# A change to a kernel

A Trainium2 kernel in Tile. Each change is traced through the code before it is run; then its result is given, and at the end why.

## The inputs

From the reference program:

~~~python
D_MODEL = 1024
BATCH = 1
SEQ = 2048
DEPTH = 1
CHUNK = 64
EPS = 1e-6
HEAD_DV = 64
MIX_W = D_MODEL
RET_W = MIX_W // 4
GLA_W = MIX_W // 4
HG_W = MIX_W - RET_W - GLA_W
RET_HEADS = RET_W // HEAD_DV
HG_HEADS = HG_W // HEAD_DV
GLA_HEADS = GLA_W // HEAD_DV
RET_DK = 64
HG_DK = 64
GLA_DK = HEAD_DV // 2
RET_KW = RET_HEADS * RET_DK
HG_FD = HG_HEADS * HG_DK
GLA_KW = GLA_HEADS * GLA_DK
GLA_RANK = 16
GLA_GATE_NORM = 16.0
ROPE_BASE = 10000.0
D_FF = 256 * ((8 * D_MODEL // 3 + 255) // 256)
CONV_W = 3
IN_SIZES = (RET_KW, RET_KW, RET_W, RET_W,
            HG_FD, HG_FD, HG_W, HG_W,
            GLA_KW, GLA_KW, GLA_W, GLA_W, GLA_RANK)
N_IN = sum(IN_SIZES)
kernel_name = "hybrid_ret_hgrn2_gla_convffn_adaln"
_drawn_inputs = setup_inputs
def setup_inputs(seed: int = 0) -> dict:
    key = jax.random.key(seed)
    ks = jax.random.split(key, 15)
    f32 = jnp.float32
    def nrm(k, shape, s):
        return jax.random.normal(k, shape, f32) * s
    return {
        "x": nrm(ks[0], (BATCH, SEQ, D_MODEL), 1.0),
        "c": nrm(ks[1], (BATCH, D_MODEL), 1.0),
        "w_in": nrm(ks[2], (DEPTH, D_MODEL, N_IN), D_MODEL ** -0.5),
        "w_gla_up": nrm(ks[3], (DEPTH, GLA_RANK, GLA_KW), GLA_RANK ** -0.5),
        "b_gla": nrm(ks[4], (DEPTH, GLA_KW), 0.01),
        "lb_logits": nrm(ks[5], (DEPTH, HG_FD), 0.5),
        "head_gain": 1.0 + nrm(ks[6], (DEPTH, MIX_W), 0.02),
        "w_out": nrm(ks[7], (DEPTH, MIX_W, D_MODEL), MIX_W ** -0.5),
        "w_ada": nrm(ks[8], (DEPTH, D_MODEL, 6 * D_MODEL), 0.5 * D_MODEL ** -0.5),
        "b_ada": nrm(ks[9], (DEPTH, 6 * D_MODEL), 0.01),
        "w_up": nrm(ks[10], (DEPTH, D_MODEL, 2 * D_FF), D_MODEL ** -0.5),
        "conv_w": nrm(ks[11], (DEPTH, CONV_W, 2 * D_FF), CONV_W ** -0.5),
        "conv_b": nrm(ks[12], (DEPTH, 2 * D_FF), 0.01),
        "w_down": nrm(ks[13], (DEPTH, D_FF, D_MODEL), D_FF ** -0.5),
        "final_gain": 1.0 + nrm(ks[14], (D_MODEL,), 0.02),
    }
def setup_inputs(seed=0):
    import zlib
    import numpy as np
    out = dict(_drawn_inputs(seed))
    spreads = {}
    factors = {'b_gla': 25.135,
     'head_gain': 71.122,
     'b_ada': 4.607,
     'conv_b': 106.994,
     'final_gain': 22.307}
    for name, (base, spread) in spreads.items():
        noise = np.random.default_rng([zlib.crc32(name.encode()), seed]).standard_normal(out[name].shape)
        drawn = base * np.exp(spread * noise) if base else spread * noise
        out[name] = __import__('jax').numpy.asarray(drawn.astype(out[name].dtype))
    for name, factor in factors.items():
        out[name] = (out[name] * factor).astype(out[name].dtype)
    return out
~~~

## The kernel

This version passes the check below. Parts that the changes do not touch are left out, as marked.

~~~python
import heapq
import math
from contextlib import ExitStack
import concourse.bass as bass
import concourse.tile as tile
from concourse import mybir
from concourse._compat import with_exitstack
F32 = mybir.dt.float32
F32R = mybir.dt.float32r
I32 = mybir.dt.int32
U32 = mybir.dt.uint32
AF = mybir.ActivationFunctionType
ALU = mybir.AluOpType
PSUM = bass.MemoryType.PSUM
P = 128
D = 1024
SEQ = 2048
KD = D // P
TB = 512
NB = SEQ // TB
NCH = TB // P
NCHUNK = SEQ // P
NTE, NTL = 6, 2
DFF = 2816
NF = DFF // P
EPS = 1e-6
FCH = [2] * 11
NSB = 2
SB = 2 * TB
ORDER = [("h", 0), ("g", 0), ("h", 1), ("h", 2), ("h", 3), ("r", 0), ("r", 1)]
KTILES = [t for kind, u in ORDER for t in {"h": [2 + u], "g": [6, 7], "r": [u]}[kind]]
V_BADA, V_BGLA, V_LB, V_HG, V_CW, V_CB, V_FG, NV = 0, 48, 49, 53, 61, 193, 237, 245
C_ID, C_CAUS, C_QD, C_KD, C_GC, C_ONE, C_SELH, C_SELG, NC_ = 0, 128, 256, 260, 264, 266, 267, 269, 273
MAGIC = float(0x5F3759DF)
NA4 = 8
NRAW = 2
# ... lines 37 to 43 stand in the diff
FIRST_GAP = 8.0
PAIR_GAP = (5.2, 6.4)
RIDE = (2.4, 7.4), (3.8, 9.0)
STAT_GAP, STAT_LAND, NORM_GAP = 2.4, 3.0, 2.0
class Clock:
    def __init__(self):
        self.t, self.n, self.due, self.line, self.busy = 0.0, 0, [], [], False
        self.riders = []
    def at(self, us, fn):
        heapq.heappush(self.due, (self.t + us, self.n, fn))
        self.n += 1
    def ride(self, fn, soon, late):
        ticket = [fn]
        def go():
            if ticket:
                ticket.pop()()
        self.at(soon, lambda: self.riders.append(go))
# ... lines 61 to 66 left out
        t, _, fn = heapq.heappop(self.due)
# ... lines 68 to 76 left out
    def chain(self, gen, us):
# ... lines 78 to 88 left out
        self.line.append((self.t + us, step))
        self._start()
    def _start(self):
        if not self.busy and self.line:
            self.busy = True
            t, step = self.line.pop(0)
            self.at(max(0.0, t - self.t), step)
@with_exitstack
def trunk(ctx, tc, xT, vecs, cvec, cst, rope, msk, wada, win, walow, wgla, wout, wup, wdown, out):
# ... lines 98 to 107 left out
    pu = mix.enter_context(tc.tile_pool(name="unit", bufs=2))
    p1 = mix.enter_context(tc.tile_pool(name="const1", bufs=1))
    pp = ctx.enter_context(tc.tile_pool(name="ps", bufs=1, space=PSUM))
# ... lines 111 to 116 left out
    def tiled(out, lhs, rhs, start=True, stop=True):
        for g in range(0, P, 32):
            T.matmul(out[g:g + 32], lhs[:, g:g + 32], rhs(g) if callable(rhs) else rhs, start=start, stop=stop)
    early_ps = acc_ps
    def late_ps(name):
        return pp.tile([P, 512], F32, tag="late", name=name, bufs=2)
# ... lines 123 to 128 left out
    V, S, G, T = nc.vector, nc.scalar, nc.gpsimd, nc.tensor
# ... lines 130 to 132 left out
    m_all = p1.tile([P, 112], U32, tag="msk", name="m_all")
# ... lines 134 to 139 left out
    def newton(x, y, n):
        V.tensor_scalar(y[:].bitcast(I32), x[:].bitcast(I32), -0.5, MAGIC, op0=ALU.mult, op1=ALU.add)
        a = small("nw", n)
        for _ in range(3):
            V.scalar_tensor_tensor(a[:], y[:], -0.5, y[:], op0=ALU.mult, op1=ALU.mult)
            V.tensor_tensor(a[:], a[:], x[:], op=ALU.mult)
            V.scalar_tensor_tensor(y[:], a[:], 1.5, y[:], op0=ALU.add, op1=ALU.mult)
    oml = p1.tile([P, 4], F32, tag="oml", name="oml")
    lb = p1.tile([P, 4], F32, tag="lb", name="lb")
# ... lines 149 to 156 left out
    V.tensor_scalar(oml[:], lb[:], -1.0, 1.0, op0=ALU.mult, op1=ALU.add)
# ... lines 158 to 162 left out
    for g in (1, 4):
        V.tensor_scalar(bada1[:, 8 * g:8 * g + 8], bada1[:, 8 * g:8 * g + 8], 1.0, None, op0=ALU.add)
# ... lines 165 to 168 left out
            raw = pw.tile([P, D], F32, tag="wraw", name=f"wada{m}", bufs=NRAW)
        nc.sync.dma_start(raw[:], wada[m])
        return raw
    def ada(m, raw=None):
        if raw is None:
            raw = ada_load(m, False)
        V.tensor_tensor_reduce(raw[:], raw[:], c_act[:], 1.0, bada1[:, m:m + 1], op0=ALU.mult, op1=ALU.add,
# ... lines 176 to 178 left out
    held = [1]
# ... lines 180 to 195 left out
    def ada_next():
        if loaded:
            pinned(lambda: ada(*loaded.pop()))
        m = later.pop(0) if later else None
        if m is not None:
            raw = p1.tile([P, D], F32, tag="wada", name=f"wada{m}", bufs=1)
            nc.sync.dma_start(raw[:], wada[m])
            loaded.append((m, raw))
    def piece(src, name, key, both=False, ahead=50, tags=(("whi", 3), ("wlo", 3))):
        ada_next()
        with tc.high_priority(offset=ahead):
# ... lines 207 to 211 left out
            raw = pw.tile([P, 1024], F32, tag="wraw", name="r" + name, bufs=NRAW)
            nc.sync.dma_start(raw[:], src)
            S.copy(hi[:], raw[:])
# ... lines 215 to 222 left out
    def split3(ps, lhs, rhs, first, last, more=False):
        T.matmul(ps, lhs[0], rhs[0], start=first, stop=False, skip_group_check=more)
        T.matmul(ps, lhs[0], rhs[1], start=False, stop=False, skip_group_check=more)
        T.matmul(ps, lhs[1], rhs[0], start=False, stop=last, skip_group_check=more)
    h = [None] * KD
    HALVES = [slice(0, TB // 2), slice(TB // 2, TB)]
    ready = {}
    def cf_gemm(name, i, parts=(slice(0, TB),)):
        if name in ready:
            return ready.pop(name)
        hi, lo = piece(win[i], name, f"i{i}")
        ps = acc_ps("ps" + name)
        for ts in parts:
            for k in range(KD):
                sl = slice(k * P, (k + 1) * P)
                split3(ps[:, ts], (hi[:, sl], lo[:, sl]), (h[k][:, 0, ts], h[k][:, 1, ts]), k == 0, k == KD - 1)
                adv(3 * M512)
        return ps
    def tf_gemm(name, i):
        if name in ready:
            return ready.pop(name)
        pss = [acc_ps(f"ps{name}_{j}") for j in range(NCH // 2)]
        for half in range(2):
            hi, lo = piece(win[i + half], f"{name}_{half}", f"i{i + half}")
            for c in range(NCH):
                o = pss[c // 2][:, (c % 2) * 256:(c % 2) * 256 + 256]
                for kk in range(4):
                    k = half * 4 + kk
                    sl = slice(kk * 256, (kk + 1) * 256)
                    cs = slice(c * P, (c + 1) * P)
                    split3(o, (h[k][:, 0, cs], h[k][:, 1, cs]), (hi[:, sl], lo[:, sl]),
                           k == 0 and c % 2 == 0, k == KD - 1 and c % 2 == 1)
                    if kk % 2:
                        adv(6 * M256)
        return pss
    def tf512(name, i):
        pss = [acc_ps(f"ps{name}_{c}") for c in range(NCH)]
        for q4 in range(4):
# ... lines 261 to 263 left out
            with tc.high_priority(offset=50):
                raw = pw.tile([P, 2, 512], F32, tag="wraw", name=f"r{name}_{q4}", bufs=NRAW)
                nc.sync.dma_start(raw[:], src)
                hi = pw.tile([P, 2, 512], F32R, tag="whi", name=f"h{name}_{q4}")
                lo = pw.tile([P, 2, 512], F32R, tag="wlo", name=f"l{name}_{q4}")
                S.copy(hi[:], raw[:])
# ... lines 270 to 276 left out
            for c in range(NCH):
                cs = slice(c * P, (c + 1) * P)
                for kk in range(2):
                    k = half * 4 + sub * 2 + kk
                    sl = slice(kk * 256, (kk + 1) * 256)
                    split3(pss[c][:].rearrange("p (a n) -> p a n", a=2), (h[k][:, 0, cs], h[k][:, 1, cs]),
                           (hi[:, :, sl], lo[:, :, sl]), k == 0, k == KD - 1)
                    adv(3 * M512)
        return pss
    def rstd(acc, name, bc, then, bank=None, gap=4.5):
        bank = bank or late_ps
        def first():
            p = bank("ss" + name)
            for c in range(NCH):
                tiled(p[:, c:c + 1], acc[:, c * P:(c + 1) * P], ones)
            x, r = small("ms" + name, NCH), small("rs" + name, NCH)
            with tc.high_priority(offset=CHAIN):
                V.tensor_scalar(x[:], p[:, 0:NCH], 1.0 / D, EPS, op0=ALU.mult, op1=ALU.add)
                newton(x, r, NCH)
            clock.at(gap, lambda: second(r))
        def second(r):
            p = bank("bc" + name)
            for c in range(NCH):
                T.matmul(p[:, c * P:(c + 1) * P], r[:, c:c + 1].to_broadcast([P, P]), ident, start=True, stop=True)
            S.copy(bc, p[:])
            then()
        return first
    def sumsq(acc, x, k, name, sl=slice(0, TB), first=None, room=None):
        if k == 0 if first is None else first:
            S.activation(acc[:, sl], x[:, sl], AF.Square)
        else:
            sq = (room or late)(f"sq{name}{k}")
            S.activation(sq[:, sl], x[:, sl], AF.Square)
            V.tensor_tensor(acc[:, sl], acc[:, sl], sq[:, sl], op=ALU.add)
# ... lines 311 to 317 left out
    def low(t, k):
        V.scalar_tensor_tensor(h[k][:, 1, :], t, SH1[:, k:k + 1], h[k][:, 0, :], op0=ALU.add, op1=ALU.subtract)
# ... lines 320 to 324 left out
            pair[0] = px.tile([P, SB], F32, tag="xy", name=name, bufs=4)
# ... lines 326 to 329 left out
    def keep_going(bank, n):
        for _ in range(n):
            T.matmul(bank[:, 0:256], ident, c_all[:, 0:256], start=True, stop=True, skip_group_check=True)
    def startup():
        x, W, pending = [], {}, []
        for k in range(KD):
            x.append(x_tile(f"x0_{k}", k))
            nc.sync.dma_start(x[k], xT[0, :, k, :])
        raws = {}
        def weight(name, i):
            if name in "fq":
                raw = pw.tile([P, 1024], F32, tag="wraw", name="r" + name, bufs=NRAW)
            else:
                raw = p1.tile([P, 1024], F32, tag="qbd", name="r" + name, bufs=3)
# ... lines 344 to 348 left out
            W[name] = [*t, raw, i]
        def cast(name):
            S.copy(W[name][0][:], W[name][2][:])
        def low_part(name):
            hi, lo, raw, i = W[name]
            V.tensor_tensor(lo[:], raw[:], hi[:], op=ALU.subtract)
        halves = {}
        def low_sum(name, j):
            hi, lo, raw, i = W[name]
            sl = slice(j * 512, (j + 1) * 512)
            ps = halves[name, j] = lev_ps(f"low{name}{j}")
            T.matmul(ps[:], ident, raw[:, sl], start=True, stop=False)
            T.matmul(ps[:], minus[:], hi[:, sl], start=False, stop=True)
        def low_out(name, j):
            S.copy(W[name][1][:, j * 512:(j + 1) * 512], halves.pop((name, j))[:])
        def cond(m):
            ada(m, raws.pop(m))
# ... lines 366 to 375 left out
        pc_ = late_ps("ct")
        T.transpose(pc_[:, 0:KD], c_row[:], ident[0:KD, 0:KD])
        cs, cc = small("csig", KD), small("ccol", KD)
        S.activation(cs[:], pc_[:, 0:KD], AF.Sigmoid)
        V.tensor_tensor(cc[:], pc_[:, 0:KD], cs[:], op=ALU.mult)
        cb = [lev_ps(f"cb{j}") for j in range(2)]
        for k in range(KD):
            T.matmul(cb[k // 4][:, (k % 4) * P:(k % 4 + 1) * P], cc[:, k:k + 1].to_broadcast([P, P]), ident, start=True, stop=True)
# ... lines 384 to 387 left out
        for j in range(2):
            S.copy(c_act[:, j * 512:(j + 1) * 512], cb[j][:])
        S.mul(minus[:], ident, -1.0)
        cond(8)
        ps = late_ps("ssn1_0")
        for c in range(NCH):
            T.matmul(ps[:, c:c + 1], acc[:, c * P:(c + 1) * P], ones, start=True, stop=True)
        ms, r = small("msn1_0", NCH), small("rsn1_0", NCH)
        V.tensor_scalar(ms[:], ps[:, 0:NCH], 1.0 / D, EPS, op0=ALU.mult, op1=ALU.add)
# ... lines 397 to 400 left out
        ps = late_ps("bcn1_0")
        for c in range(NCH):
            T.matmul(ps[:, c * P:(c + 1) * P], r[:, c:c + 1].to_broadcast([P, P]), ident, start=True, stop=True)
# ... lines 404 to 407 left out
        S.copy(bc[:], ps[:])
        pf, pq = acc_ps("pshfh0_0"), acc_ps("pshqh0_0")
        pv = [acc_ps(f"psvgh0_0_{j}") for j in range(NCH // 2)]
        def put(kind, k, w):
            two = (0, 1) if w == 0 else (0,)
            if kind in "fq":
                sl = slice(k * P, (k + 1) * P)
                for p in two:
                    T.matmul((pf if kind == "f" else pq)[:], W[kind][w][:, sl], h[k][:, p, :],
                             start=k == 0 and w == 0 and p == 0, stop=k == KD - 1 and w == 1, skip_group_check=True)
            else:
                sl = slice((k % 4) * 256, (k % 4 + 1) * 256)
                for c in range(NCH):
                    for p in two:
                        T.matmul(pv[c // 2][:, (c % 2) * 256:(c % 2) * 256 + 256], h[k][:, p, c * P:(c + 1) * P],
                                 W[f"v{k // 4}"][w][:, sl], start=k == 0 and w == 0 and p == 0 and c % 2 == 0,
# ... lines 424 to 433 left out
        for k, (ld, first, then, wl, wc) in enumerate(plan):
# ... lines 435 to 439 left out
            if k == 0:
# ... lines 441 to 445 left out
                parts[1].add("q")
            for name in wc:
                cast(name)
                parts[0].add(name)
# ... lines 450 to 454 left out
            if wl:
                low_part(wl)
                parts[1].add(wl)
# ... lines 458 to 461 left out
        return W
    def norm1_stat(b):
        acc = new_acc(f"n1_{b}")
        xr, sq = {}, {}
        def part(k):
            if k > 1 and k - 2 in sq:
                pinned(lambda: V.tensor_tensor(acc[:], acc[:], sq[k - 2][:], op=ALU.add))
# ... lines 469 to 479 left out
        clock.ride(rstd(acc, f"n1_{b}", bc1[b][:], lambda: done.add(("n1", b)), gap=14.0), 30.0, 34.0)
    def norm1_h(b):
        clock.until(lambda: ("n1", b) in done)
        for k in range(KD):
            t = tmp(f"xn{b}_{k}")
            nc.sync.dma_start(t[:], xT[b, :, k, :])
            scaled(t[:], bc1[b][:], k)
            high(t[:], k, f"{b}_")
            low(t[:], k)
    def new_qbd(name, n=64):
        q = p1.tile([P, 2, TB], F32, tag="qbd", name="qb" + name, bufs=3)
        for r0 in range(0, P, n):
            G.memset(q[r0:r0 + n, 1 - r0 // n % 2, :], 0.0)
        return q
# ... lines 494 to 502 stand in the diff
    def tok_evac(vsg, pss):
        v, sg = vsg
        for j, ps in enumerate(pss):
            p3 = ps[:].rearrange("p (c n) -> p c n", n=256)
            c2 = slice(2 * j, 2 * j + 2)
            S.copy(v[:, c2, :], p3[:, :, 0:P])
            S.activation(sg[:, c2, :], p3[:, :, P:256], AF.Sigmoid)
            marked(V.tensor_tensor(sg[:, c2, :], sg[:, c2, :], p3[:, :, P:256], op=ALU.mult))
    def tok_evac4(vsg, pss, at):
        v, sg = vsg
        for c, ps in enumerate(pss):
            gate = ps[:, at + P:at + 256]
            S.copy(v[:, c, :], ps[:, at:at + P])
            S.activation(sg[:, c, :], gate, AF.Sigmoid)
            marked(V.tensor_tensor(sg[:, c, :], sg[:, c, :], gate, op=ALU.mult))
    def post(o, sg, name):
# ... lines 519 to 521 left out
        ms = small("oms" + name)
        V.tensor_reduce(ms[:], sq[:].rearrange("p (a e) -> p a e", e=64), axis=mybir.AxisListType.X, op=ALU.add)
        V.tensor_scalar(ms[:], ms[:], 1.0 / 64, EPS, op0=ALU.mult, op1=ALU.add)
        rs = small("ors" + name)
        newton(ms, rs, 8)
        V.tensor_tensor(o8, o8, rs[:].unsqueeze(2).to_broadcast([P, 8, 64]), op=ALU.mult)
        marked(V.tensor_tensor(o[:], o[:], sg[:], op=ALU.mult))
    def transposed(b, pos, o, name):
        ps = late_ps("oT" + name)
        for c in range(NCH):
            T.transpose(ps[:, c * P:(c + 1) * P], o[:, c, :], ident)
        oT = pa.tile([P, 2, TB], F32R, tag="a4k", name="oT" + name)
        g = vec[:, V_HG + pos:V_HG + pos + 1]
        with tc.high_priority(offset=CHAIN):
# ... lines 536 to 571 stand in the diff
        cur, tree = f[:], []
        for s in LEVELS:
            ev = cur.rearrange("p (n t) -> p n t", t=2)
            tree.append(ev)
            nn = TB // (2 * s)
            cur = e[:, EOFF[2 * s]:EOFF[2 * s] + nn]
            V.tensor_tensor(cur, ev[:, :, 0], ev[:, :, 1], op=ALU.mult)
        return tree, cur
    def gated(name, b, ui, pos, kq, q, decay, subs, qk, sel):
        Sst = states[ui]
        tree, cur = decay
        two = len(subs) > 1
        parts = [slice(0, 64), slice(64, P)] if two else [slice(0, P)]
        attns, nears = [], []
        yield from room(len(subs))
        for i, _ in enumerate(subs):
            at = pa.tile([P, 8 * P], F32, tag="a4k", name=f"at{name}_{i}")
            G.memset(at[:], 0.0)
            attns.append(at)
            near = pu.tile([P, 8, 32], F32, tag="rope" if i else "near", name=f"near{name}_{i}", bufs=1)
            G.memset(near[:], 0.0)
            nears.append(near)
        nh = 2 * len(subs)
        def faded(li):
# ... lines 596 to 599 left out
            def of_q():
                return V.tensor_tensor(qv, qv, ev[:, :, 0:1].unsqueeze(1).to_broadcast([P, 2, nn, s]), op=ALU.mult)
            def of_k():
                return V.tensor_tensor(kv, kv, ev[:, :, 1:2].to_broadcast([P, nn, s]), op=ALU.mult)
# ... lines 604 to 606 left out
        def ahead(li):
            s = LEVELS[li]
            S.copy(qc[:].rearrange("p h (n s) -> p h n s", s=s),
                   q[:].rearrange("p h (n t s) -> p h n t s", t=2, s=s)[:, :, :, 1, :])
            S.copy(kc_[:], kq[:])
        def level(li, first):
# ... lines 613 to 615 left out
            for c in range(NCH):
                for k0 in [g for g in range(0, P, 32) if g % w < max(s, 32)]:
                    r0 = k0 // w * w
                    at = c * P + r0
                    n, p0 = (c, k0) if s <= 16 else (c // 2, k0 + s * (c % 2))
                    for ps, rs in zip(pss, parts):
                        if first:
                            rhs = qc[rs, :, at // 2:(at + w) // 2].rearrange("p h (n s) -> p h n s", s=s)
                        else:
                            rhs = q[rs, :, at:at + w].rearrange("p h (n t s) -> p h n t s", t=2, s=s)[:, :, :, 1, :]
                        T.matmul(ps[p0:p0 + 32, o + n * w:o + (n + 1) * w].rearrange("p (h n s) -> p h n s", h=2, s=s),
                                 (kc_ if first else kq)[rs, c * P + k0:c * P + k0 + 32], rhs, start=True, stop=True)
        def laid(li, first):
# ... lines 629 to 631 left out
            cols = slice(o, o + (128 if s < 64 else 256))
            for ps, at, near in zip(pss, attns, nears):
                if s <= 16:
                    mk = m_all[:, 16 * li:16 * li + 16].rearrange("p (n s) -> p n s", s=s)
                    V.copy_predicated(near[:].rearrange("p a (n t s) -> p a n t s", t=2, s=s)[:, :, :, 1, :],
                                      mk.unsqueeze(1).to_broadcast([P, 8, 16 // s, s]),
                                      ps[:, cols].rearrange("p (a n s) -> p a n s", a=8, s=s))
                else:
                    for r0 in range(0, P, w):
                        for odd in range(2):
                            p0 = r0 + s * odd
                            S.copy(at[r0:r0 + s, :].rearrange("p (c o h n) -> p c o h n", c=2, o=2, h=2)[:, :, odd, :, r0 + s:r0 + w],
                                   ps[p0:p0 + s, cols].rearrange("p (c h n) -> p c h n", c=2, h=2))
                if s == 16:
                    for r0 in range(0, P, 32):
                        S.copy(at[r0:r0 + 32, :].rearrange("p (a n) -> p a n", a=8)[:, :, r0:r0 + 32],
                               near[r0:r0 + 32])
# ... lines 649 to 652 left out
        for li in range(0, 8, 2):
            pss = [lev_ps(f"lv{name}_{li}") for _ in parts]
            pair_ = li < 6
            if li == 0:
                dots = late_ps("dt" + name)
                for c in range(NCH):
                    tiled(dots[:, c * nh:(c + 1) * nh], qk[:, c * P:(c + 1) * P], sel)
# ... lines 660 to 664 left out
            with tc.high_priority(offset=CHAIN):
# ... lines 666 to 668 left out
                if li == 0:
                    pairs = dots[:, 0:NCH * nh].rearrange("p (a n) -> p a n", n=len(subs))
                    for i, near in enumerate(nears):
                        V.copy_predicated(near[:], m_all[:, 80:112].unsqueeze(1).to_broadcast([P, 8, 32]),
                                          pairs[:, :, i:i + 1].to_broadcast([P, 8, 32]))
                laid(li, pair_)
                if pair_:
                    laid(li + 1, False)
                if li < 4:
                    faded(li + 2)
            adv((2 if pair_ else 1) * ML)
            if li:
                clock.pick()
            if li == 4:
                yield None
            if pair_:
                yield PAIR_GAP[two]
        yield 4.0
        ps = late_ps("kT" + name)
        for c in range(NCH):
            T.transpose(ps[:, c * P:(c + 1) * P], kq[:, c * P:(c + 1) * P], ident)
# ... lines 690 to 698 stand in the diff
        for c in range(NCH):
# ... lines 700 to 706 stand in the diff
        for i, (rows, v, sg) in enumerate(subs):
            if i:
# ... lines 709 to 718 stand in the diff
        held[0] -= len(subs)
        for i, o in enumerate(os):
            yield POST_GAP if i == 0 else 3.0
            yield from room(1)
            transposed(b, pos + i, o, f"{name}_{i}")
            adv(MT)
    def unit_h(b, u, pos):
        nm = f"h{b}_{u}"
        kq = pu.tile([P, TB], F32, tag="k", name="k" + nm, bufs=3)
        f = pu.tile([P, TB], F32, tag="f", name="f" + nm, bufs=3)
        e = pu.tile([P, TB], F32, tag="e", name="e" + nm)
        ps = cf_gemm("hf" + nm, 4 * u + 1)
        sf, sn = tmp("sf" + nm), tmp("sn" + nm)
        S.activation(sf[:], ps[:], AF.Sigmoid)
        S.activation(sn[:], ps[:], AF.Sigmoid, scale=-1.0)
        V.tensor_scalar(f[:], sf[:], oml[:, u:u + 1], lb[:, u:u + 1], op0=ALU.mult, op1=ALU.add)
        S.activation(kq[:], sn[:], AF.Copy, scale=oml[:, u:u + 1])
        ps = cf_gemm("hq" + nm, 4 * u)
# ... lines 737 to 744 left out
        for hh, (r0, r1) in enumerate(rows):
            S.copy(q[r0:r1, hh, :], sq[r0:r1, :])
        decay = decays(f, e)
        subs = [(rows, *tok_tiles(nm))]
        clock.chain(gated(nm, b, u, pos, kq, q, decay, subs, qk, selh), 7.5 if b == u == 0 else 4.5)
        tok_evac(subs[0][1:], tf_gemm("vg" + nm, 4 * u + 2))
    alow = p1.tile([P, KD, 32], F32R, tag="alow", name="alow")
    gup = p1.tile([32, P], F32, tag="gup", name="gup")
    def gla_weights():
        raw = pt.tile([P, KD, 16], F32, tag="te", name="alraw", bufs=NTE)
        nc.sync.dma_start(raw[:], walow)
        last = [S.copy(alow[:, :, 0:16], raw[:]).ins,
# ... lines 757 to 759 left out
        return last
    def unit_g(b, pos):
        nm = f"g{b}"
        kq = pu.tile([P, TB], F32, tag="k", name="k" + nm, bufs=3)
        f = pu.tile([P, TB], F32, tag="f", name="f" + nm, bufs=3)
        e = pu.tile([P, TB], F32, tag="e", name="e" + nm)
        ps = acc_ps("al" + nm)
        for k in range(KD):
            T.matmul(ps[0:32, :], alow[:, k, :], h[k][:, 0, :], start=(k == 0), stop=False)
            T.matmul(ps[0:32, :], alow[:, k, :], h[k][:, 1, :], start=False, stop=(k == KD - 1))
            adv(2 * M512)
        al = tmp("al" + nm, (32, TB))
        S.copy(al[:], ps[0:32, :])
        ps = cf_gemm("ak" + nm, 17)
        S.mul(kq[:], ps[:], 32.0 ** -0.5)
        ps = cf_gemm("aq" + nm, 16)
        qs = tmp("q" + nm)
        S.copy(qs[:], ps[:])
        ps = early_ps("z" + nm)
        T.matmul(ps[:], gup[:], al[:], start=True, stop=True)
        adv(4 * M512)
# ... lines 781 to 783 left out
        S.activation(t[:], t[:], AF.Exp, scale=-1.0)
        S.activation(t[:], t[:], AF.Ln, bias=ones)
        V.scalar_tensor_tensor(t[:], z[:], 0.0, t[:], op0=ALU.min, op1=ALU.subtract)
        S.activation(f[:], t[:], AF.Exp, scale=1.0 / 16)
# ... lines 788 to 790 left out
        decay = decays(f, e)
        subs = []
        q = new_qbd(nm, 32)
        for i in range(2):
            rows = [(32 * i, 32 * i + 32), (64 + 32 * i, 96 + 32 * i)]
            for r0, r1 in rows:
                S.copy(q[r0:r1, i, :], qs[r0:r1, :])
            subs.append((rows, *tok_tiles(f"{nm}_{i}")))
        clock.chain(gated(nm, b, 4, pos, kq, q, decay, subs, qk, selg), 12.5)
        pss = tf512(f"vg{nm}", 18)
        for i in range(2):
            tok_evac4(subs[i][1:], pss, 256 * i)
    rots = {}
    def unit_r(b, r, pos):
        nm = f"r{b}_{r}"
        if r == 0:
            rots[b] = pu.tile([P, NCH, 2, 32], F32, tag="rope", name="rope" + nm, bufs=1)
            nc.sync.dma_start(rots[b][:], rope[b])
        cos, sin = (rots[b][:, :, i, :] for i in range(2))
        kk = pu.tile([P, NCH, P], F32, tag="kk", name="kk" + nm)
        kc = pu.tile([P, TB], F32, tag="k", name="kc" + nm, bufs=3)
        q = p1.tile([P, 2, TB], F32, tag="qbd", name="q" + nm, bufs=3)
        vsg = tok_tiles(nm)
        pss = tf512("qkvg" + nm, 22 + 4 * r)
        a, bb = ([tmp(f"{n}{i}{nm}") for i in range(2)] for n in ("ra", "rb"))
        for c, ps in enumerate(pss):
            S.copy(a[0][:, c * P:(c + 1) * P], ps[:, 0:P])
            S.copy(a[1][:, c * P:(c + 1) * P], ps[:, P:256])
        tok_evac4(vsg, pss, 256)
        s4 = sin.unsqueeze(2).to_broadcast([P, NCH, 2, 32])
        for x, y in zip(a, bb):
# ... lines 822 to 826 left out
            V.tensor_tensor(x8, x8, cos.unsqueeze(2).to_broadcast([P, NCH, 4, 32]), op=ALU.mult)
            V.tensor_tensor(x4[:, :, :, 0, :], x4[:, :, :, 0, :], y4[:, :, :, 0, :], op=ALU.subtract)
            V.tensor_tensor(x4[:, :, :, 1, :], x4[:, :, :, 1, :], y4[:, :, :, 1, :], op=ALU.add)
        kd = c_all[:, C_KD + 2 * r:C_KD + 2 * r + 2]
        V.tensor_tensor(kk[:].rearrange("p c (h n) -> p c h n", n=64),
                        a[1][:].rearrange("p (c h n) -> p c h n", c=NCH, n=64),
                        kd.unsqueeze(1).unsqueeze(3).to_broadcast([P, NCH, 2, 64]), op=ALU.mult)
        clock.chain(retention(nm, b, r, pos, a[0], kk, kc, q, vsg), 14.5 if b < 3 else 11.0)
    def retention(nm, b, r, pos, a, kk, kc, q, vsg):
        v, sg = vsg
        Sst = states[5 + r]
        gc = c_all[:, C_GC + r:C_GC + r + 1]
        qps, kps = lev_ps("qT" + nm), lev_ps("kT" + nm)
        for c in range(NCH):
            T.transpose(qps[:, c * P:(c + 1) * P], a[:, c * P:(c + 1) * P], ident)
        for c in range(NCH):
            T.transpose(kps[:, c * P:(c + 1) * P], kk[:, c, :], ident)
        qn = pu.tile([P, TB], F32, tag="f", name="qn" + nm, bufs=3)
        with tc.high_priority(offset=CHAIN):
            S.copy(kc[:], kps[:])
            S.copy(q[:, 0, :], qps[:])
            S.activation(qn[:], qps[:], AF.Copy, scale=gc)
        ps = late_ps("u" + nm)
# ... lines 850 to 856 stand in the diff
        at = pa.tile([P, 8 * P], F32, tag="a4k", name="at" + nm)
        pss = [lev_ps(f"sc{nm}_{hh}") for hh in range(2)]
        for c in range(NCH):
            for g in range(0, P, 32):
                for ps, r0 in zip(pss, (0, 64)):
                    T.matmul(ps[g:g + 32, c * P:(c + 1) * P], kc[r0:r0 + 64, c * P + g:c * P + g + 32],
                             q[r0:r0 + 64, 0, c * P:(c + 1) * P], start=True, stop=True)
        with tc.high_priority(offset=CHAIN):
            for hh, ps in enumerate(pss):
                V.tensor_tensor(at[:].rearrange("p (c h n) -> p c h n", c=NCH, h=2)[:, :, hh, :],
                                ps[:].rearrange("p (c n) -> p c n", n=P),
# ... lines 868 to 880 stand in the diff
        adv(MO)
        yield None
        yield POST_GAP
        yield from room(1)
        transposed(b, pos, o, nm)
        adv(MT)
    x1 = [None] * KD
    x1d = {(b, m): pdr.tile([P, TB], F32, tag=f"x1d{b}_{m}", name=f"x1d{b}_{m}") for b in range(NB) for m in range(KD)}
    h2d = {(b, m): pdr.tile([P, TB], F32, tag=f"h2d{b}_{m}", name=f"h2d{b}_{m}") for b in range(NB) for m in range(KD)}
    gs = {(s, i, k): pdr.tile([P, TB], F32, tag=f"gs{s}_{i}_{k}", name=f"gs{s}_{i}_{k}")
          for s in range(NSB) for i in range(1, 8) for k in range(NF // 2)}
    sums = {}
    def new_sums(key):
        n = f"sums{key[0]}{key[1]}"
        sums[key] = pdr.tile([P, 4, 512], F32, tag=n, name=n)
        return sums[key]
    def weight_sums(kind, n):
        src = wdown if kind == "d" else wup
        all_done()
        t1, t2, t3 = (px.tile([P, SB], F32, tag="xy", name=f"ws{kind}{n}_{i}", bufs=4) for i in range(3))
# ... lines 901 to 904 left out
        def add():
            V.tensor_tensor(s1, a21, a22, op=ALU.add)
# ... lines 907 to 913 left out
        in_turn(add, rest)
    waiting = []
    def in_turn(*steps):
        waiting.extend(steps)
        def go():
            if waiting:
                pinned(waiting.pop(0))
        for i, _ in enumerate(steps):
            clock.at(LAND + 2.0 * i, go)
    def all_done():
        while waiting:
            waiting.pop(0)()
# ... lines 926 to 929 left out
    def out_part(b, half, wp, ps, m, ks):
        ops = oTs[b][4 * half:4 * half + 4]
        for k in ks:
            ws = slice(k * 256 + (m % 2) * P, k * 256 + (m % 2) * P + P)
            split3(ps[:], (wp[0][:, ws], wp[1][:, ws]), (ops[k][:, 0, :], ops[k][:, 1, :]), k == 0, k == 3, True)
            adv(3 * M512)
    def out_begin(b, half, i):
        wp = out_piece(b, half, i)
        pss = [acc_ps(f"y{b}_{half}_{m}") for m in (2 * i, 2 * i + 1)]
        for m, ps in zip((2 * i, 2 * i + 1), pss):
            out_part(b, half, wp, ps, m, range(3))
        return wp, pss
    def out_half(b, half, acc=None, after_pieces=None, begun=(), own=None):
        all_done()
        for i in range(4):
            wp, pss = begun[i] if i < len(begun) else (out_piece(b, half, i), None)
            if i == 3 and after_pieces:
                after_pieces()
            for m in (2 * i, 2 * i + 1):
# ... lines 949 to 951 left out
                ps = pss[m % 2] if pss else acc_ps(f"y{b}_{half}_{m}")
                out_part(b, half, wp, ps, m, range(3, 4) if pss else range(4))
                with tc.high_priority(offset=HOT):
                    marked(V.scalar_tensor_tensor(x1[m], ps[:], G1[:, m:m + 1], x1[m], op0=ALU.mult, op1=ALU.add))
# ... lines 956 to 960 left out
    def out_finish(b, after_pieces=None, begun=(), own=None):
# ... lines 962 to 965 left out
        def part(m):
# ... lines 967 to 971 left out
            if m == KD - 1:
                done.add(("n2", b))
# ... lines 974 to 981 left out
        clock.at(6.0, rstd(acc, f"n2_{b}", bc[:], then if b else lambda: put_off.append(then), gap=8.0 if b < NB - 1 else 10.0))
# ... lines 983 to 986 left out
    def hc_tile(name):
        pool, tag, bufs, whole = hc_room.pop(0)
# ... lines 989 to 994 left out
        tag, bufs = take("w4", W4)
# ... lines 996 to 1000 left out
    def split(src, hi, lo):
        S.copy(hi, src)
        marked(V.tensor_tensor(lo, src, hi, op=ALU.subtract))
# ... lines 1004 to 1015 left out
    def product(ps, A, B, i, first):
        for k in range(4):
            sl = slice(k * P, (k + 1) * P)
            split3(ps[:], (A[i][0][:, sl], A[i][1][:, sl]), B[i, k],
                   first and k == 0, k == 3, not first)
            adv(3 * M512)
    made = {}
    def early_sums(k):
        all_done()
        t1, t2 = (px.tile([P, SB], F32, tag="xy", name=f"es{k}_{i}", bufs=4) for i in range(2))
        b11, b12, b21, b22 = t1[:, 0:TB], t1[:, TB:SB], t2[:, 0:TB], t2[:, TB:SB]
        for dst, src in ((b11, h2d[0, k]), (b12, h2d[1, k]), (b22, h2d[1, k + 4]), (b21, h2d[0, k + 4])):
            nc.sync.dma_start(dst, src[:])
# ... lines 1029 to 1031 left out
        t3 = px.tile([P, SB], F32, tag="xy", name=f"es{k}_2", bufs=4)
# ... lines 1033 to 1038 left out
        def two():
# ... lines 1040 to 1043 left out
        in_turn(one, two)
    def load_made(i, tile):
        r = []
        for k in range(4):
            x = tile(f"hm{i}_{k}")
            G.dma_start(x[:], made[i, k][:])
            r.append(x)
        return r
    def split_made(B, i, raw):
        for k, x in enumerate(raw):
# ... lines 1054 to 1058 left out
    with tc.manual_schedule(engines={DVE, ACT, SP}):
        W0 = startup()
        last = gla_weights()
        masks = msk[:, 0:320].rearrange("p (l n) -> p l n", n=64)
        first = list(last)
        for g in range(4):
            rs = slice(32 * g, 32 * g + 32)
            first.append(nc.sync.dma_start(m_all[rs, 0:80].rearrange("p (l n) -> p l n", n=16), masks[rs, :, 16 * g:16 * g + 16]).ins)
            first.append(nc.sync.dma_start(m_all[rs, 80:112].bitcast(F32), cst[rs, C_ID + 32 * g:C_ID + 32 * g + 32]).ins)
# ... lines 1068 to 1073 left out
    for b in range(NB):
# ... lines 1075 to 1079 left out
        for i, (kind, u) in enumerate(ORDER):
# ... lines 1081 to 1084 left out
            if b and i:
                job = []
                if b == NB - 1 and 2 <= i <= 5:
                    job.append(lambda k=i - 2: early_sums(k))
                n = {1: [0, 0, 0, 0, 2, 2, 2], 2: [0, 1, 2, 2, 2, 2, 2], 3: [0, 0, 1, 1, 1, 1, 1]}[b][i]
                job += [lambda: weight_sums(*jobs.pop(0))] * n
                for n, fn in enumerate(job):
# ... lines 1092 to 1096 left out
            if b == 1 and i == 3:
# ... lines 1098 to 1100 left out
                put_off.pop()()
# ... lines 1102 to 1110 left out
    with tc.high_priority(offset=300):
        A = {}
        for i in range(2):
            r = tmp(f"r0{i}_0_0")
            nc.sync.dma_start(r[:], wup[0][:, 512 * i:512 * i + 512])
            up_op(A, 0, 0, i + 1, r[:])
    begun = late_ps("X0_0"), lev_ps("Y0_0")
    for i, ps in zip((1, 2), begun):
# ... lines 1119 to 1124 left out
    with tc.high_priority(offset=100):
        out_begun.append(out_begin(NB - 1, 1, 1))
# ... lines 1127 to 1177 left out
    def up_weights(s, f, A=None):
        nm = f"{s}_{f}"
# ... lines 1180 to 1197 left out
        V.tensor_tensor(s1[:], rg[0], rg[1], op=ALU.add)
# ... lines 1199 to 1206 left out
        for j, t in enumerate((s1, s2, s3, s4)):
            nc.sync.dma_start(d[:, j, :], t[:])
        return A
    def conv(s, u, t, y):
        cw = vec2[:, 3 * t:3 * t + 3]
        S.activation(y[:], u[:, 2:SB + 2], AF.Identity, bias=vec2[:, V_CB - V_CW + t:V_CB - V_CW + t + 1], scale=cw[:, 2:3])
        V.scalar_tensor_tensor(y[:], u[:, 1:SB + 1], cw[:, 1:2], y[:], op0=ALU.mult, op1=ALU.add)
        V.scalar_tensor_tensor(y[:], u[:, 0:SB], cw[:, 0:1], y[:], op0=ALU.mult, op1=ALU.add)
        if s < NSB - 1:
            G.tensor_copy(halo[:, t, :], u[:, SB:SB + 2])
    even = [None]
    def up_second(st):
        s, f, A, B, X, Z, u2, uv, ug = st
        nm = f"{s}_{f}"
        product(X, A, B, 4, False)
        with tc.high_priority(offset=HOT):
            S.copy(ug[:, 2:514], X[:])
        product(Z, A, B, 3, False)
        with tc.high_priority(offset=HOT):
            V.tensor_tensor(uv[:, 514:SB + 2], Z[:], u2[:], op=ALU.add)
        yv = px.tile([P, SB], F32, tag="xy", name="yv" + nm, bufs=4)
        conv(s, uv, f, yv)
        yg = px.tile([P, SB], F32, tag="xy", name="yg" + nm, bufs=4)
# ... lines 1230 to 1243 left out
        for i, dst, x, z in ((5, a0, b0, a0), (7, b0, b, b0), (6, b, b, a0), (4, a, a, b)):
            V.tensor_tensor(dst, x, z, op=ALU.subtract)
            nc.sync.dma_start(gs[s, i, k][:], dst)
    def up_first(s, f, A, B, before, begun=None):
        nm = f"{s}_{f}"
        X, Y = begun or ((late_ps if s and not f else acc_ps)("X" + nm), lev_ps("Y" + nm))
# ... lines 1250 to 1282 left out
        before = None
# ... lines 1284 to 1307 left out
    def down_norm(s, h, y, acc, bc, bank=None):
        b = 2 * s + h
        order = [6, 7, 0, 1, 2, 3, 4, 5] if h == 0 else range(KD)
        def scale(m):
# ... lines 1312 to 1333 left out
    def last_product(s, y, acc):
# ... lines 1335 to 1342 left out
        def add(bank, p, cols, last=False):
# ... lines 1344 to 1356 left out
        def norm(t, p, sq, banks):
# ... lines 1358 to 1367 left out
            def scale(m, bc):
# ... lines 1369 to 1466 left out
    for _ in ahead:
# ... lines 1468 to 1472 left out
def _constants(np):
# ... lines 1474 to 1480 left out
    rope = np.stack([tab(np.cos(ang)), tab(np.sin(ang))], 3)
# ... lines 1482 to 1485 left out
    gc = np.exp(lg * P)
# ... lines 1487 to 1492 left out
    for n, r0 in enumerate((0, 64, 32, 96)):
# ... lines 1494 to 1501 left out
def _pack(np, a):
# ... lines 1503 to 1532 left out
    col = lambda v: v.reshape(-1, P).T
# ... lines 1534 to 1537 left out
    cst, rope, msk = _constants(np)
# ... lines 1539 to 1563 left out
~~~

## The check

Each version is built for the chip and then run in the instruction-level simulator with its race detector on. The run must end, and the outputs must be finite and agree with the reference within bounds. A version can fail by a data race, a semaphore race, a deadlock, NaN or inf, wrong values, a read of memory that it has not written, or a refusal by the build. The simulator fills memory that was never written with NaN and refuses most reads of bytes that still belong to an earlier tile. Tile gives a tile its slot at its first write; tiles of one tag take their slots in the order in which the code first writes them, while other ready work may be reordered; a deadlock over slots is found when the kernel is built. The race detector takes semaphore waits and drains, with what follows from them, as order. Queue order serves between TensorE's matmuls and transposes, except in the row-tile case below; on another engine it does not order a compute instruction's write after an earlier compute instruction's read, whatever the distance. It also counts as data races, when nothing orders them, two engines on one PSUM bank and 32-partition quadrant, reads included; two matmuls from different row tiles of one tiling mode into one bank and quadrant; and two Pool instructions in which different Q7 cores both read or both write the same 16 partitions, the cores being counted from each operand's start partition. A wait on an engine's compute instruction covers its earlier compute instructions. Most reads of SBUF or PSUM bytes last written under another tensor's name are refused, padding included.

## Change 1, to the kernel above

~~~diff
--- before.py
+++ after.py
@@ -37,7 +37,7 @@
 HOT = 600
 CHAIN = 400
 AFTER = 200
-M512, M256, MF, ML, MT, MO, MS = 0.227, 0.12, 0.224, 0.5, 0.44, 1.7, 0.85
+M512, M256, MF, ML, MT, MO, MS = 0.227, 0.12, 0.224, 0.5, 0.44, 1.3, 0.85
 LEVEL_GAP = (3.2, 4.2)
 POST_GAP = 21.0
 LAND = 7.5
@@ -494,9 +494,6 @@
     states = [p1.tile([P, 64], F32, tag=f"S{i}", name=f"S{i}") for i in range(7)]
     qc = p1.tile([P, 2, TB // 2], F32, tag="qc", name="qc")
     kc_ = p1.tile([P, TB], F32, tag="kc", name="kc")
-    wide = [p1.tile([P, NCH, P], F32, tag=f"W{i}", name=f"W{i}") for i in range(3)]
-    for st in wide:
-        G.memset(st[:], 0.0)
     def tok_tiles(name):
         return (pu.tile([P, NCH, P], F32, tag="v", name="v" + name, bufs=3),
                 pu.tile([P, NCH, P], F32, tag="sg", name="sg" + name, bufs=3))
@@ -536,36 +533,33 @@
             S.activation(oT[:, 0, :], ps[:], AF.Copy, scale=g)
             V.scalar_tensor_tensor(oT[:, 1, :], ps[:], g, oT[:, 0, :], op0=ALU.mult, op1=ALU.subtract)
         oTs[b][pos] = oT
-    def attn_out(name, b, attn, v, qn, W):
-        ps = late_ps("o" + name)
+    def attn_out(name, b, attn, v, ql, Sc):
+        pss = [late_ps(f"o{name}_{hh}") for hh in range(2)]
         for c in range(NCH):
-            oc = ps[:, c * P:(c + 1) * P]
             inter = not (b == 0 and c == 0)
+            cs = slice(c * 64, c * 64 + 64)
             if inter:
-                tiled(oc, qn[:, c * P:(c + 1) * P], W[:, c, :], stop=False)
-            for hh in range(2):
+                for hh, ps in enumerate(pss):
+                    for g in range(0, P, 32):
+                        T.matmul(ps[g:g + 32, cs], ql(hh)[:, c * P + g:c * P + g + 32], Sc[hh * 64:hh * 64 + 64, c, :],
+                                 start=True, stop=False)
+            for hh, ps in enumerate(pss):
                 at, col = attn[hh]
-                tiled(oc[:, hh * 64:hh * 64 + 64], at[:, (c * 2 + col) * P:(c * 2 + col + 1) * P],
-                      v[:, c, hh * 64:hh * 64 + 64], start=not inter, stop=hh == 1 or not inter)
-        return ps
+                tiled(ps[:, cs], at[:, (c * 2 + col) * P:(c * 2 + col + 1) * P],
+                      v[:, c, hh * 64:hh * 64 + 64], start=not inter)
+        return pss
     def carry(b, Sst, ps, decay):
-        W = wide.pop(0)
-        wide.append(W)
-        at = pu.tile([P, NCH - 1, 64], F32, tag="Sc", name="Sc", bufs=2)
-        halves = slice(0, 64), slice(64, P)
+        Sc = pu.tile([P, NCH, 64], F32, tag="Sc", name="Sc", bufs=2)
         if b:
-            for rs in halves:
-                S.copy(W[rs, 0, rs], Sst[rs, :])
+            S.copy(Sc[:, 0, :], Sst[:])
         for c in range(NCH):
             last = c == NCH - 1
-            dst, u = Sst[:] if last else at[:, c, :], ps[:, c * 64:c * 64 + 64]
+            dst, u = Sst[:] if last else Sc[:, c + 1, :], ps[:, c * 64:c * 64 + 64]
             if b == 0 and c == 0:
                 V.tensor_copy(dst, u)
             elif not last or b < NB - 1:
-                V.scalar_tensor_tensor(dst, at[:, c - 1, :] if c else Sst[:], decay(c), u, op0=ALU.mult, op1=ALU.add)
-        for rs in halves:
-            S.copy(W[rs, 1:NCH, rs], at[rs, :, :])
-        return W
+                V.scalar_tensor_tensor(dst, Sc[:, c, :] if c else Sst[:], decay(c), u, op0=ALU.mult, op1=ALU.add)
+        return Sc
     LEVELS = [1, 2, 4, 8, 16, 32, 64]
     EOFF = {2: 0, 4: 256, 8: 384, 16: 448, 32: 480, 64: 496, 128: 504}
     def decays(f, e):
@@ -690,9 +684,6 @@
         kT = pu.tile([P, NCH, P], F32, tag="kT", name="kT" + name, bufs=1)
         with tc.high_priority(offset=CHAIN):
             S.copy(kT[:].rearrange("p c n -> p (c n)"), ps[:])
-            if not two:
-                r0, r1 = subs[0][0][1]
-                S.copy(q[r0:r1, 0, :], q[r0:r1, 1, :])
         adv(MT)
         yield RIDE[0]
         ps = late_ps("u" + name)
@@ -700,7 +691,7 @@
             tiled(ps[:, c * 64:c * 64 + 64], kT[:, c, :],
                   lambda g: subs[g // 32 % len(subs)][1][:, c, g // 64 * 64:g // 64 * 64 + 64])
         with tc.high_priority(offset=CHAIN):
-            W = carry(b, Sst, ps, lambda c: cur[:, c:c + 1])
+            Sc = carry(b, Sst, ps, lambda c: cur[:, c:c + 1])
         adv(ML)
         yield RIDE[1]
         os = []
@@ -709,10 +700,11 @@
                 yield RIDE[1]
             o = pu.tile([P, NCH, P], F32, tag="o", name=f"o{name}_{i}")
             heads = [(at, i) for at in attns] if two else [(attns[0], hh) for hh in range(2)]
-            ps = attn_out(f"{name}_{i}", b, heads, v, q[:, i, :], W)
+            pss = attn_out(f"{name}_{i}", b, heads, v, lambda hh: q[hh * 64:hh * 64 + 64, i if two else hh, :], Sc)
             adv(MO)
             with tc.high_priority(offset=CHAIN):
-                S.copy(o[:].rearrange("p c e -> p (c e)"), ps[:])
+                for hh, ps in enumerate(pss):
+                    S.copy(o[:, :, hh * 64:hh * 64 + 64], ps[:, 0:256].rearrange("p (c e) -> p c e", e=64))
             with tc.high_priority(offset=AFTER):
                 post(o, sg, f"{name}_{i}")
             os.append(o)
@@ -850,7 +842,7 @@
         for c in range(NCH):
             tiled(ps[:, c * 64:c * 64 + 64], kk[:, c, :], lambda g: v[:, c, g // 64 * 64:g // 64 * 64 + 64])
         with tc.high_priority(offset=CHAIN):
-            W = carry(b, Sst, ps, lambda c: gc)
+            Sc = carry(b, Sst, ps, lambda c: gc)
         adv(2 * MT + ML)
         yield 3.5
         yield from room(1)
@@ -868,13 +860,13 @@
                                 causal.unsqueeze(1).to_broadcast([P, NCH, P]), op=ALU.mult)
         adv(MS)
         yield 3.0
-        ps = attn_out(nm, b, [(at, hh) for hh in range(2)], v, qn, W)
+        pss = attn_out(nm, b, [(at, hh) for hh in range(2)], v, lambda hh: qn[hh * 64:hh * 64 + 64, :], Sc)
         o = pu.tile([P, NCH, P], F32, tag="o", name="o" + nm)
         qd = c_all[:, C_QD + 2 * r:C_QD + 2 * r + 2]
         with tc.high_priority(offset=CHAIN):
-            V.tensor_tensor(o[:].rearrange("p c (h e) -> p c h e", e=64),
-                            ps[:].rearrange("p (c h e) -> p c h e", h=2, e=64),
-                            qd.unsqueeze(1).unsqueeze(3).to_broadcast([P, NCH, 2, 64]), op=ALU.mult)
+            for hh, ps in enumerate(pss):
+                S.activation(o[:, :, hh * 64:hh * 64 + 64], ps[:, 0:256].rearrange("p (c e) -> p c e", e=64), AF.Copy,
+                             scale=qd[:, hh:hh + 1])
         with tc.high_priority(offset=AFTER):
             post(o, sg, nm)
         held[0] -= 1
~~~

### Trace

1. The diff, hunk by hunk.
   - `MO` drops from 1.7 to 1.3. It feeds only `adv(MO)`, so it shifts the emission clock.
   - `wide` (three `[P, NCH, P]` tiles, tags W0 to W2) and its Pool memsets are removed.
   - `attn_out` takes two `late` PSUM tiles of 256 used columns each, instead of one of 512. The inter-chunk product becomes K=64 per head, from `ql(hh)` and `Sc`.
   - `carry` returns `Sc`, `[P, 4, 64]`, tag "Sc", bufs=2. The block-diagonal copies into W go.
   - `gated` loses the copy `q[r0:r1, 0] <- q[r0:r1, 1]`. Its evacuation becomes two `S.copy`.
   - `retention` passes `qn` halves and `Sc`. Its evacuation becomes two `S.activation` with `scale=qd[:, hh:hh+1]`.

2. `MO`: a smaller advance means later clock steps are emitted at slightly different code positions. Every tile keeps its tracked dependencies. What matters is whether a chain step moves past a slot holder; step 9 takes that up.

3. Removal of `wide`: printed uses were `wide.pop(0)` and `wide.append(W)` in the old `carry`, both gone. The names `W` in `startup` are a local dict. No printed line reads the removed tiles. SBUF loses 3 × 2048 B per partition and gains 2 × 256 B, since Sc grows from 768 to 1024 B. Space shrinks.

4. `carry`, by hand.
   - b=0. c=0: `dst = Sc[:, 1]`, `V.tensor_copy(dst, u)`. c=1: `Sc[:, 2] = Sc[:, 1]*decay + u`. c=2: `Sc[:, 3] = Sc[:, 2]*decay + u`. c=3: `dst = Sst`, input `Sc[:, 3]`. `Sc[:, 0]` is never written. Is it read? `inter = not (b == 0 and c == 0)` skips exactly that read, and c=0 takes the `tensor_copy` arm. Closed.
   - b=1. `S.copy(Sc[:, 0], Sst)`. c=0: `Sc[:, 1] = Sst*decay + u`. c=3 writes `Sst` on VectorE after ScalarE's read of it. Both are whole-tile accesses under the tile's own name, so the write-after-read gets its wait from Tile's tracking.
   - b=3. c=3 is skipped by `not last or b < NB - 1`. Sc slots 0 to 3 are all written and `Sst` is not needed again.
   The old `at[:, c - 1]` held the state entering chunk c, and the new `Sc[:, c]` holds that same state. The recurrence is unchanged.

5. Head selection in the inter product. Unit h passes `q[hh*64:hh*64+64, hh, :]`. `S.copy(q[r0:r1, hh, :], sq[r0:r1, :])` fills head hh's rows in plane hh, and `new_qbd` with n=64 zeroes the opposite plane (r0=0 zeroes plane 1, r0=64 zeroes plane 0). With the two head halves as rows, the read finds real data. The lines naming `rows` in unit_h are left out, but the removed copy used `subs[0][0][1]` to merge the second head into plane 0 for a read of all 128 partitions, which fits 64:128. Does anything still need plane 0 rows 64:128? After the levels, q is read only through `ql`. The removed copy has no remaining reader.

6. Unit g: `q[hh*64:hh*64+64, i, :]`. For i=0, rows 0:32 and 64:96 hold data. `new_qbd(nm, 32)` zeroes plane 0 at r0=32 and r0=96, and plane 1 at r0=0 and r0=64. State rows by quadrant come from `subs[g // 32 % 2]` and column block `g // 64`: rows 0:32 are sub 0 head 0, 32:64 sub 1 head 0, 64:96 sub 0 head 1, 96:128 sub 1 head 1. Contracting rows 0:64 with q plane i keeps only sub i head 0, because the other 32 rows of q are zero. Rows 64:128 give head 1. The values equal the block-diagonal product.

7. Matmul legality and PSUM state.
   - `lhsT` is `[64, 32]` and `rhs` is `[64, 64]`, both starting at partition 0 or both at 64. Output is 32 partitions at g. The Trainium skill (TensorE: Matmul & The Clock Gate) takes the tile position from those starts, and both are legal.
   - Could two row tiles meet in one bank and quadrant? Head 0 (rows 0:64) always writes `pss[0]`, and head 1 (rows 64:128) always writes `pss[1]`. Two live tiles never share a bank. The following `tiled` products use K=128, another tiling mode, for which queue order serves. This closes the bank question; with both heads in one bank it would have been a race.
   - Flags, bank of head 0, b=1: at c=0, start=True in quadrants 0, 32, 64, 96 on columns 0:64, then attention with start=False adds. At c=1, start=True on columns 64:128 clears the whole bank's bits per quadrant, as the Trainium skill (PSUM — Partial Sum Buffer) says, but not data. Columns 0:64 are finished. At c=3 the same holds. For b=0, c=0 the attention product has start=True, so nothing stale is added. `stop` has no arithmetic effect.
   - No other group is open in that bank and quadrant at the time, since both products of a chunk complete before the next chunk starts.

8. Evacuation. `ps[:, 0:256]` as `(c e)` with e=64 is `[P, 4, 64]`, matching `o[:, :, hh*64:hh*64+64]`. Columns written are c*64 to c*64+64 for c=0..3, so exactly 0:256, and columns 256:512 are never read. The two halves cover all 128 columns of `o` before `post`. In retention, the old VectorE product multiplied head h by `qd[:, h]` per partition, and the new `AF.Copy` with a `[P, 1]` scale does the same multiplication. ScalarE may read PSUM, and the ACTIVATE form takes a pointer scale. `qn` is the scaled q over all 128 rows, whose halves match state rows hh*64.

9. Slots, "late", bufs=2. Each `attn_out` interleaves both tiles over c, so it needs both slots at once. Who else holds a late slot for long? The `u` tile is drained by `carry`; `kT`, `ss`, `bc`, `oT` and `dt` are drained within the step that writes them. An exception is X0_0 of `begun = late_ps("X0_0"), lev_ps("Y0_0")`, evacuated for the last time much later, in `up_second`.
   Could the last retention (pos 7, b=3) reach `attn_out` after that? `out_begin` uses `range(3)`, which leaves out pos 7, so pos 7 may still be pending around X0_0. If its `attn_out` came after X0_0, the second late tile would wait on X0_0's drain, a possible cycle.
   Evidence on the position: the score step in the same chain already needs two `lev` tiles together. Acc takes four banks in `tf512`, and late takes two, so at most two banks remain for lev; the score step must therefore precede Y0_0 to be comfortable. `attn_out` follows it by only 3.0 µs, while the pending part afterwards is `POST_GAP` of 21.0 µs, ending in `transposed`, which needs one late slot. X0_0 fits in that long gap. Lines 1102 to 1110, which fix the exact place, are left out. This remains a residual risk, not a finding.

10. Slots, "Sc", bufs=2. Sc now lives from `carry` to the last `attn_out`, where W had three copies. In `gated` the chain lets the next one start at `li == 4`; a next one that is `gated` too must pass its pairs at 5.2 or 6.4 µs each, a 4.0 gap and a ride before its own `carry`. The first needs one or two rides of 3.8 to 9.0 µs from `carry`. So between `gated` chains at most two Sc are live by these gaps. A third would wait for matmuls whose inputs do not depend on it. No cycle appears in the printed lines.

11. Weighing. The arithmetic, masks, coverage of writes and operand legality all hold. The riskiest new access is the pair of K=64 row-tile matmuls at rows 0 and 64, closed by `for hh, ps in enumerate(pss)`, which gives each row tile its own bank. The remaining doubt is the late-slot pressure around X0_0, where the deciding lines are left out. The forecast is that the version passes, with a deadlock as the likeliest alternative.

Verdict before the run: it passes the check (chance of passing: 80 in 100).

### Result

The version deadlocked.

~~~text
DeadlockException: Deadlock detected!
Tile wsd0_0_6706 (needed by I-6709, InstDMACopy from kernel.py::893) is waiting for a slot of tag 'xy' of pool 'x' (bufs=4); all of that tag's slots are held by x1_0_0_3896, x1_0_2_3937, x1_0_4_3986, x1_0_6_4063.
Tile nearg1_1_5147 (needed by I-5148, InstMemset from kernel.py::586) is waiting for a slot of tag 'rope' of pool 'unit' (bufs=1); all of that tag's slots are held by roper0_0_2979.
Tile nearh1_0_0_4362 (needed by I-4363, InstMemset from kernel.py::586) is waiting for a slot of tag 'near' of pool 'unit' (bufs=1); all of that tag's slots are held by nearh0_3_0_2826.
Tile oh0_1_0_2627 (needed by I-2686, InstTensorCopy from kernel.py::707) is waiting for a slot of tag 'o' of pool 'unit' (bufs=2); all of that tag's slots are held by og0_0_2081, og0_1_2241.
Tile oTg0_0_2729 (needed by I-2730, InstMatmult from kernel.py::529) is waiting for a slot of tag 'late' of pool 'ps' (bufs=2); all of that tag's slots are held by oh0_1_0_0_2628, oh0_1_0_1_2629.
Tile hqkvgr0_0_1_3209 (needed by I-3211, InstTensorCopy from kernel.py::269) is waiting for a slot of tag 'whi' of pool 'w' (bufs=3); all of that tag's slots are held by hqkvgr0_0_0_2994, hvgh0_3_0_2761, hvgh0_3_1_2858.
Tile rqkvgr0_0_3_3329 (needed by I-3330, InstDMACopy from kernel.py::266) is waiting for a slot of tag 'wraw' of pool 'w' (bufs=2); all of that tag's slots are held by rqkvgr0_0_1_3207, rqkvgr0_0_2_3277.
Tile wada23_3275 (needed by I-3276, InstDMACopy from kernel.py::202) is waiting for a slot of tag 'wada' of pool 'const1' (bufs=1); all of that tag's slots are held by wada22_2990.
If the tiles on a line above must be live at the same time, raise bufs= for their tag or give some of them another tag.
  line 1552, in kernel: nc = _build(arrays)
  line 1545, in _build: with tile.TileContext(nc) as tc:
~~~

## Trying a fix

Two `late` slots are held by `oh0_1_0_0` and `oh0_1_0_1`, the pair that `attn_out` now writes for unit h0_1. Their `S.copy` evacuation needs `oh0_1_0`, of tag `o`, bufs=2. Both `o` slots are held by `og0_0` and `og0_1`, which are freed only after `transposed`, whose first tile `oTg0_0` needs a `late` slot. Unit g waits `POST_GAP` before that, so h0_1's `attn_out` comes first in the code. Before the change one blocked output took one `late` slot, and the transposes used the other. Taking `pss` as two `late` tiles set the fault off; step 9 left the wait for `o` out. The repair must let a third output be evacuated while two await their transposes: three `o` slots, at both allocations. The remaining lines of the message follow from this stall or stand behind it.

~~~diff
--- before.py
+++ after.py
@@ -699,5 +699,5 @@
             if i:
                 yield RIDE[1]
-            o = pu.tile([P, NCH, P], F32, tag="o", name=f"o{name}_{i}")
+            o = pu.tile([P, NCH, P], F32, tag="o", name=f"o{name}_{i}", bufs=3)
             heads = [(at, i) for at in attns] if two else [(attns[0], hh) for hh in range(2)]
             pss = attn_out(f"{name}_{i}", b, heads, v, lambda hh: q[hh * 64:hh * 64 + 64, i if two else hh, :], Sc)
@@ -862,5 +862,5 @@
         yield 3.0
         pss = attn_out(nm, b, [(at, hh) for hh in range(2)], v, lambda hh: qn[hh * 64:hh * 64 + 64, :], Sc)
-        o = pu.tile([P, NCH, P], F32, tag="o", name="o" + nm)
+        o = pu.tile([P, NCH, P], F32, tag="o", name="o" + nm, bufs=3)
         qd = c_all[:, C_QD + 2 * r:C_QD + 2 * r + 2]
         with tc.high_priority(offset=CHAIN):
~~~

With three `o` slots, `oh0_1_0` is written beside `og0_0` and `og0_1`, both `late` slots drain, and `oTg0_0` follows. The old kernel could have three outputs outstanding at a transpose and no more, so three slots likely suffice. The slot adds 2048 bytes per partition, while the change freed 6144 and spent 512. The risks left are the pair of `late` tiles meeting `X0_0`, and two slots of tag `Sc`; either would be another deadlock. Chance of passing: 77 in 100.

The patched version passed the check.

The run confirms that a third `o` slot cures the fault: both pair tiles can be evacuated before g's transposes. It also clears, for this build, the forecast's two risks, `X0_0` and tag `Sc`; the patched version was not run on a chip. No order is added and no part of the change is given up. The price is 2048 bytes per partition. Neither `bufs=3` line was tested alone, and that the message's other lines follow from the stall is likely, not shown.

## Why change 1 failed

A slot is freed only when its tile's last use has run, and the tiles of one tag take their slots in code order. The rule rests on the way Tile gives out slots and on the message. What protected these lines before was, by inference, `attn_out` writing a single `late` tile. The order in which the old kernel emitted its steps is not shown: `MO` changed too, and lines of the clock are left out. The count in the fix of three outputs outstanding "and no more" rests on that order as well.

On a chip. The build stops while the instructions are being ordered, so no program exists and nothing reaches a chip.

The trace in hindsight. Step 9 went wrong. It saw that `attn_out` holds both late slots at once, but tested this only against "`begun = late_ps("X0_0"), lev_ps("Y0_0")`". It set `oT` aside as "drained within the step that writes them", without asking what the evacuation of the new pair waits for.

No step visited tag "o". Its tiles took the default `bufs=2` of pool "unit", and unit g makes one per entry of `subs` and keeps both through `yield POST_GAP`. A list of holder and waiter for "late" and "o" together closes the loop: `oT` needs late, the late pair needs `o`, and `o` needs `oT`.

Step 11 named deadlock as the alternative, but for the pair at X0_0. The patched version passed with that pair as it was. Its pass also bears out the conclusions of steps 4 to 8 on values, coverage and banks, and that of step 10 on two "Sc" slots.

To carry over. When a change makes one step take all slots of a tag, list what the instructions that free them must still obtain, and check whether the holders of those things need the first tag, directly or through others, before they can be released.
